# A change to a kernel

A Trainium2 kernel in raw Bass. Each change is traced through the code before it is run; then its result is given, and at the end why.

## The inputs

From the reference program:

~~~python
D_MODEL = 1024
BATCH = 1
SEQ = 2048
DEPTH = 1
EXPAND = 2
D_MIX = EXPAND * D_MODEL
D_CONV = D_MIX // 2
D_GMLP = D_MIX - D_CONV
CONV_GROUPS = 8
CONV_GROUP_DIM = D_CONV // CONV_GROUPS
GMLP_HEADS = 8
GMLP_HEAD_DIM = D_GMLP // GMLP_HEADS
CONV_WIDTH = 31
CONV_HALF = CONV_WIDTH // 2
CHUNK = 128
EPS = 1e-6
D_IN = 3 * D_CONV + 3 * D_GMLP
SPLITS = (D_CONV, 2 * D_CONV, 3 * D_CONV, 3 * D_CONV + D_GMLP, 3 * D_CONV + 2 * D_GMLP)
_first_inputs = first_inputs
_narrow_inputs = first_inputs
D_MIX_2 = D_MODEL
HYENA_WIDTH = D_MIX_2 // 2
POOL_WIDTH = D_MIX_2 - HYENA_WIDTH
HYENA_ORDER = 2
N_DIRECTIONS = 2
SHORT_CONV = 3
FILTER_EMB = 33
FILTER_BANDS = (FILTER_EMB - 1) // 2
FILTER_HIDDEN = 64
FAST_DECAY_PCT = 0.3
SLOW_DECAY_PCT = 1.5
DECAY_TARGET = 1e-2
POOL_WINDOWS = (2, 4, 8, 16)
POOL_GROUP = POOL_WIDTH // len(POOL_WINDOWS)
HYENA_IN = (HYENA_ORDER + 1) * HYENA_WIDTH
PROJ_WIDTH = HYENA_IN + HYENA_WIDTH + 2 * POOL_WIDTH
GRID_W = 64
ATT_HEADS = 8
def setup_inputs(seed=0):
    out = dict(first_inputs(seed))
    for name, value in second_inputs(seed + 1).items():
        if name != "x":
            out[name + "_2"] = value
    for name, value in third_inputs(seed + 2).items():
        if name != "x":
            out[name + "_3"] = value
    return out
def setup_inputs(seed=0):
    import zlib
    import numpy as np
    out = dict(_drawn_inputs(seed))
    spreads = {}
    factors = {'b_out_3': 8.0}
    for name, (base, spread) in spreads.items():
        noise = np.random.default_rng([zlib.crc32(name.encode()), seed]).standard_normal(out[name].shape)
        drawn = base * np.exp(spread * noise) if base else spread * noise
        out[name] = __import__('jax').numpy.asarray(drawn.astype(out[name].dtype))
    for name, factor in factors.items():
        out[name] = (out[name] * factor).astype(out[name].dtype)
    return out
~~~

## The kernel

This version passes the check below. Parts that the changes do not touch are left out, as marked.

~~~python
import math
from contextlib import ExitStack
import numpy as np
import concourse.bass as bass
from concourse import mybir
F32 = mybir.dt.float32
F32R = mybir.dt.float32r
ACT = mybir.ActivationFunctionType
ALU = mybir.AluOpType
AXX = mybir.AxisListType.X
S_LEN = 2048
D = 1024
# ... lines 13 to 17 left out
class Sig:
    def __init__(self, c, sem, step, n):
        self.c, self.sem, self.step, self.n, self.at = c, sem, step, n, {}
    def up(self, ev):
        self.n[0] += self.step
        if self.c.counting:
            assert ev not in self.at, ev
            self.at[ev] = self.n[0]
        assert self.at[ev] == self.n[0], ev
        return self.sem, self.step
# ... lines 28 to 31 left out
    def end(self):
        return self.sem, max(self.at.values(), default=0)
class Count:
    def wait_ge(self, sem, value):
        return self
    def then_inc(self, sem, value):
        return self
# ... lines 39 to 45 left out
        self.c, self.banks = c, banks
        self.restart()
        self.bank, self.before = {}, {}
# ... lines 49 to 53 left out
        self.before[key] = self.held.get(b)
# ... lines 55 to 59 left out
def make_context(nc, ctx, A):
    c = K()
    c.nc, c.A, c.counting = nc, A, True
    c.sigs, c.more_banks = [], []
    def sig(name, on=None, step=1):
        if on is None:
            s = Sig(c, ctx.enter_context(nc.semaphore(name)), step, [0])
        else:
            s = Sig(c, on.sem, step, on.n)
        c.sigs.append(s)
        return s
    def dsig(name, on=None):
        return sig(name, on, 16)
    c.sig, c.dsig = sig, dsig
    c.NF = 52688
    c.pair = ctx.enter_context(nc.sbuf_tensor("pair", [128, 2, 128], mybir.dt.int32))
    c.zb = ctx.enter_context(nc.sbuf_tensor("zeros", [128, 512], mybir.dt.bfloat16))
    base = (int(nc.sbuf_base) + 31) // 32 * 32
    c.P = [ctx.enter_context(nc.psum_tensor(f"ps{i}", [128, 512], F32)) for i in range(8)]
    c.banks = Banks(c, c.P)
# ... lines 80 to 85 left out
    def view(name, off, *dims, r=False):
        n = 1
        for d in dims:
            n *= d
        assert off + n <= c.NF, (name, off, dims)
        v = nc.alloc_sbuf_tensor_at(name, [128, n], F32R if r else F32, offset=base + 4 * off, align_bytes=4)[:, :]
        if len(dims) == 2:
            return v.rearrange("p (a b) -> p a b", b=dims[1])
        if len(dims) == 3:
            return v.rearrange("p (a b c) -> p a b c", b=dims[1], c=dims[2])
        return v
    c.view = view
    c.ident = view("ident", take(128), 128)
    c.ones = view("ones", take(128), 128)
# ... lines 100 to 102 left out
    c.base = c.top
# ... lines 104 to 113 left out
    c.by_act, c.by_dve = sig("bank_read_by_act"), sig("bank_read_by_dve")
# ... lines 115 to 123 left out
    return c.by_act[key] if key in c.by_act.at else c.by_dve[key]
def take_bank(e, c, key, banks=None):
    banks = banks or c.banks
    p = banks.take(key)
    before = banks.before[key]
    if before is not None:
        e.wait_ge(*emptied(c, before))
    return p
# ... lines 132 to 134 left out
class Stream:
    def __init__(self, c, blk, off, ring, tiles, ahead):
        self.c, self.blk, self.ring, self.tiles = c, blk, ring, tiles
        self.raw = c.view(f"wraw_{blk}", off, 2, 1024)
        self.H = c.view(f"wsplit_{blk}", off + 2048, ring, 2048, r=True)
# ... lines 140 to 156 left out
    def high(self, e, n):
# ... lines 158 to 165 left out
    def cols(self, e, p, n, tb, pieces=range(8)):
# ... lines 167 to 173 left out
    def rows(self, e, out, n, i):
        c, s = self.c, n % self.ring
        tb, j = i // 4, (i % 4) * 128
# ... lines 177 to 184 left out
def out_half(e, c, p, KT, yh, yl, WO, h, before=None):
# ... lines 186 to 193 left out
def rsqrt(e, c, out, in_, scale, chain, ev):
    e.activation(out, in_, ACT.Ln, scale=scale, bias=c.eps[:in_.shape[0], :]).then_inc(*chain.up((ev, 0)))
    e.wait_ge(*chain[ev, 0])
    return e.activation(out, out, ACT.Exp, scale=-0.5).then_inc(*chain.up((ev, 1)))
def transform_constants():
# ... lines 199 to 216 left out
    k["k_wk"] = wk
    wa = np.zeros((128, 2, 128))
    wb = np.zeros((128, 2, 128))
    for e in range(2):
        wa[e::2, e, :] = wk[:64]
# ... lines 222 to 228 stand in the diff
    for b in range(32):
        for q in range(2):
            j = 2 * b + q
            re, im = slice(64 * q, 64 * q + 32), slice(64 * q + 32, 64 * q + 64)
            if j:
                th = TWO_PI * ((n2 * (j + 128 * k2)) % 4096) / 4096
                cs, sn = np.cos(th), np.sin(th)
                wx[re, b, 0, q], wx[im, b, 0, q] = cs, sn
                wx[re, b, 1, q], wx[im, b, 1, q] = -sn, cs
                wi[0, q, :, b, q, 0, :], wi[1, q, :, b, q, 0, :] = cs.T, -sn.T
# ... lines 239 to 242 left out
            wx[re, 0, 0, 0, 0] = 1.0
            wx[re, 0, 1, 0, 0] = alt
            wi[0, 0, 0, 0, 0, 0, :] = 1.0
            wi[1, 0, 0, 0, 0, 0, :] = alt
            for v in range(1, 32):
                f = 128 * v if v < 16 else 64 + 128 * (v - 16)
                row, cc = (re, 0) if v < 16 else (im, 1)
                th = TWO_PI * ((n * f) % 4096) / 4096
                wx[row, 0, 0, 0, v] = np.cos(th)
# ... lines 252 to 263 stand in the diff
    ang = f32(2.0 * math.pi) * np.arange(L, dtype=f32)[:, None] / f32(L)
    bands = np.linspace(1e-4, 15, 16, dtype=f32)[None, :]
    z = np.concatenate([t, np.cos(bands * ang), -np.sin(bands * ang)], axis=-1).astype(f32)
    i = np.arange(64)
    tf = np.stack([32 * i + n for n in range(32)])
    tb = np.stack([2048 - n - 32 * i for n in range(32)])
    k["k_z"] = np.concatenate([z[tf.reshape(-1)].T, z[np.minimum(tb, L - 1).reshape(-1)].T], 0)
# ... lines 271 to 279 stand in the diff
            if q < w // 2:
                ec[g, q] = w / (q + w // 2)
# ... lines 282 to 286 left out
def window_constants():
    win = np.zeros((2, 4, 16, 3, 32), np.float32)
# ... lines 289 to 325 left out
    L = c.b1 = K()
    R0, R2, view, take = c.R0, c.R2, c.view, c.take
    param_cols(c)
    L.ss, L.rstd = view("b1_ss", take(16), 16), view("b1_rstd", take(16), 16)
    L.ms, L.cs = view("b1_ms", take(16), 16), view("b1_cs", take(8), 8)
    L.rows = [view(f"b1_x{i}", R0 + 16384 + i * 1024, 1024) for i in range(16)]
    L.wa = view("w_ada", R0, 4, 8, 512)
    L.xt = [view(f"x_t{tb}", o, 8, 512) for tb, o in enumerate((R2 + 10240, R2 + 14336, R0 + 16384, R0 + 24576))]
    L.wg = [view(f"w_gate{q}", R2 + 1024 * q, 8, 128) for q in range(2)]
# ... lines 335 to 337 left out
    L.W = Stream(c, 1, R2, 4, tiles, lambda n: 2 if n > 40 and n % 2 else 1)
    L.srow = view("ada_row", R2 + 8192, 2048)
    L.grow, L.brow = view("gate_row_sb", R2 + 10240, 1024), view("gate_bias", R2 + 11264, 1024)
    L.tmp = view("ht_tmp", R2 + 6144, 4, 512)
    L.junk = view("b1_junk", R2 + 6144, 1024)
    L.praw = view("par_raw", R2 + 8192, 4, 128)
    o = R2 + 10240
    L.AP = [view("conv_in0", o, 2080), view("conv_in1", o + 2080, 2080)]
    L.CV = view("conv_acc", o + 4160, 2048)
    L.sgt = view("b1_sig", o + 6208, 2, 512)
    L.ost = view("b1_ost", o + 7232, 2, 512)
    L.bst = view("v_stats", take(384), 16, 24)
    L.mv, L.rs = view("v_mv", take(32), 16, 2), view("v_rs", take(16), 16)
    L.s2 = view("x1_ss", take(32), 2, 16)
    L.WO = view("wo1", R0, 16, 2048, r=True)
    L.woraw = view("wo1_raw", R2 + 12288, 4, 1024)
    L.LD = view("o1_ld", R2, 4, 1024)
    L.BT, L.wsT = view("sg_bias", R2 + 4096, 8, 128), view("w_s_t", R2 + 5120, 8, 128)
    L.fg, L.gate = view("final_g", R2 + 6144, 1024), view("gate_b", R2 + 7168, 1024)
    p = [R2 + 8192, R2 + 12288]
    L.yh = [view(f"o1_yh{q}", p[q], 2, 1024, r=True) for q in range(2)]
    L.yl = [view(f"o1_yl{q}", p[q] + 2048, 2, 1024, r=True) for q in range(2)]
    L.sq = [view(f"o1_sq{q}", p[q] + 1024, 1024) for q in range(2)]
    L.red = [view(f"o1_red{q}", p[q] + 3072, 256) for q in range(2)]
    L.mu = [view(f"o1_mu{q}", p[q] + 3328, 128) for q in range(2)]
    L.rsd = [view(f"o1_rsd{q}", p[q] + 3456, 128) for q in range(2)]
    L.X, L.CB = view("o1_x", R2 + 16384, 1024), [L.LD[:, 0, :], view("o1_conv", R2 + 17408, 1024)]
    L.T = [view(f"o1_t{q}", p[q], 1024) for q in range(2)] * 8
    L.T[15] = L.CB[1]
    L.sq0 = view("o1_sq_first", p[0] + 2048, 1024)
    L.GR = c.nc.dram_tensor("gate_row", (1024,), F32, kind="Internal").ap()
    L.VR = c.nc.dram_tensor("v_rows", (S_LEN, D), F32, kind="Internal").ap()
    L.slots, n = [], 0
    for ch in range(8):
        L.slots += [("w", n), ("w", n + 1)]
        for tb in range(4):
# ... lines 374 to 378 left out
        for tb in range(4):
# ... lines 380 to 385 left out
    L.conv, jobs = {}, []
    for at, s in enumerate(L.slots):
        many = {"glu": 4, "a": 4, "gate": 4, "bg": 2, "u": 2, "v": 6, "conv": 62}.get(s[0], 0)
        L.conv[at], jobs = jobs[:many], jobs[many:]
        if s[0] == "conv":
            jobs = [(s[1], h, j) for h in range(2) for j in range(31)]
    L.conv_rest = jobs
    L.ostr, L.sgr, L.sg_user = {}, {}, {}
# ... lines 394 to 401 left out
    L.ost_at = {n: s for s, n in L.ostr.items()}
    sig, dsig = c.sig, c.dsig
    L.par_zero, L.par_ld, L.par_tr = sig("par_zero"), dsig("par_ld"), sig("par_turned")
    L.x_ld = [dsig(f"x_ld{q}") for q in range(4)]
    L.ost_out = [dsig(f"b1_out{q}", L.x_ld[q]) for q in range(2)]
    L.wa_ld = [dsig(f"w_ada_ld{q}") for q in range(2)]
    L.brow_ld = dsig("gate_bias_ld")
    L.stat, L.scaled = sig("b1_row_stats"), sig("b1_rows_scaled")
    L.ada, L.ms_done = sig("ada_done"), sig("ada_shift_scale")
    L.gate_st = dsig("gate_row_st")
    L.pads = sig("conv_pads")
    L.conv_step = sig("conv_step")
    L.cv_out = [dsig(f"conv_out{h}") for h in range(2)]
    L.ws_ld = [dsig(f"w_scale_ld{q}", s) for q, s in enumerate(L.wa_ld + [L.brow_ld, L.gate_st])]
    L.bn = sig("v_stats_done")
    L.wo_ld = [dsig(f"wo_ld{r}") for r in range(4)]
    L.wo_hi, L.wo_lo_dve, L.wo_lo_pool = sig("wo_hi"), sig("wo_lo_dve"), sig("wo_lo_pool")
    c.wo_ld, c.wo_hi, c.wo_lo_dve, c.wo_lo_pool = L.wo_ld, L.wo_hi, L.wo_lo_dve, L.wo_lo_pool
    L.mv_done, L.o_ld, L.c_ld = sig("v_mean_var"), [dsig(f"o1_ld{q}") for q in range(4)], dsig("o1_const_ld")
    L.o_act, L.o_dve, L.o_pool, L.o_pe = sig("o1_act"), sig("o1_dve"), sig("o1_pool"), sig("o1_pe")
    L.x_in = [dsig(f"x_in{q}", s) for q, s in enumerate(L.cv_out + L.o_ld[2:4])]
    L.cv_ld = [L.o_ld[0], dsig("o1_conv_ld", L.brow_ld)]
    L.xin, L.x1_st = dsig("o1_x_ld"), dsig("x1_st")
def b1_sp(e, c):
    L, A = c.b1, c.A
# ... lines 427 to 475 left out
    L = c.b1
# ... lines 477 to 484 left out
    L = c.b1
# ... lines 486 to 491 left out
    L = c.b1
    e.dma_start(L.CB[i % 2].rearrange("p (k t) -> p k t", k=8), by_channels(c.Y[0:8], i)).then_inc(*L.cv_ld[i % 2].up(("conv", i)))
def b1_gate_load(e, c, i):
    L = c.b1
    e.dma_start(L.LD[:, 1, :].rearrange("p (k t) -> p k t", k=8), by_channels(c.GD[0:8], i)).then_inc(*L.o_ld[1].up(i))
def b1_v_load(e, c, i):
    L = c.b1
    e.dma_start(L.LD[:, 2, :], L.VR[i * 128:(i + 1) * 128, :]).then_inc(*L.o_ld[2].up(i))
def b1_u_load(e, c, i):
    L = c.b1
    e.dma_start(L.LD[:, 3, :].rearrange("p (k t) -> p k t", k=8), by_channels(c.Y[8:16], i)).then_inc(*L.o_ld[3].up(i))
def b1_out_sp(e, c):
    L = c.b1
# ... lines 505 to 536 left out
    L = c.b1
    return [c.proj[1, 46, ("v", 14)], c.w_lo[1, 47], c.by_act["v", 46, 3, 14], L.bn[3, 14, 1], L.cv_out[0][7], L.cv_out[1][7],
            L.ost_out[0].end(), L.ost_out[1].end(), L.wo_lo_dve[1, 10], L.wo_lo_pool[1, 11]]
def b1_act(e, c):
    L, A, col = c.b1, c.A, c.col
# ... lines 542 to 557 left out
    def factors(h):
        e.wait_ge(*L.stat["sq", 8 * h + 7])
        hs = slice(8 * h, 8 * h + 8)
# ... lines 561 to 601 left out
        elif s[0] in ("glu", "bg"):
# ... lines 603 to 610 left out
        elif s[0] in ("gate", "v"):
# ... lines 612 to 691 left out
def b1_out_act(e, c):
# ... lines 693 to 695 left out
    def high(i):
# ... lines 697 to 703 left out
    def result(i):
        s, T = L.s2[:, 0, i:i + 1], L.T[i]
# ... lines 706 to 841 left out
def b1_first_dve(e, c, i):
# ... lines 843 to 847 left out
    elif i == 6:
        e.wait_ge(*L.c_ld["ws"])
        for g in range(2):
            e.wait_ge(*L.o_pe["sum", g])
            for j in range(4):
                h = 4 * g + j
                done = c.by_dve.up(("sum", g)) if j == 3 else L.o_dve.up(("bt", h))
# ... lines 855 to 880 left out
def b1_norm_dve(e, c, i):
# ... lines 882 to 895 left out
    for h in range(8):
        g, j = h // 4, h % 4
        done = c.by_dve.up(("sp", i, g)) if j == 3 else L.o_dve.up(("vb", i, h))
# ... lines 899 to 1076 left out
def b1_last_out(e, c):
# ... lines 1078 to 1080 left out
    for k in range(16):
# ... lines 1082 to 1088 left out
        ks = slice((k % 8) * 128, (k % 8) * 128 + 128)
# ... lines 1090 to 1161 left out
def b2_layout(c):
# ... lines 1163 to 1210 left out
    B = c.b1
# ... lines 1212 to 1225 left out
    L.yg, L.T, L.junk = view("o2_gated", R0 + 40960, 512), view("o2_t", R0 + 41472, 1024), view("o2_junk", R0 + 42496, 512)
    L.sq, L.pg = view("o2_sq", R0 + 47104, 1024), view("post_g", R0 + 48128, 1024)
    L.X = view("o2_x", R0 + 49152, 2, 1024)
    L.sm = view("o2_sum", c.base, 2, 128)
# ... lines 1230 to 1232 left out
def o2_signals(c):
    L, B, H = c.b2, c.b1, c.hy
# ... lines 1235 to 1241 stand in the diff
    L = c.b1
    return [L.o_pe["out", 15, 1], L.o_act["rstd2", 1], L.o_dve["x1", 15], L.o_pool["x", 15], L.x1_st[15]]
def mlp_loads(c):
    L, A = c.b2, c.A
    out = []
    for h in range(2):
        out.append((L.WF[33 * h:33 * h + 33, 0, 64 * h:64 * h + 64], A["filt_w1_2"][0]))
        out.append((L.WF[64 * h:64 * h + 64, 1, 64 * h:64 * h + 64], A["filt_w2_2"][0]))
        out.append((L.WF[64 * h:64 * h + 64, 2, 64 * h:64 * h + 64], A["filt_w3_2"][0]))
# ... lines 1251 to 1253 left out
def b2_sp(e, c):
    L, A = c.b2, c.A
    for s in L.slots:
# ... lines 1257 to 1285 left out
        elif s[0] == "short":
# ... lines 1287 to 1290 left out
            for n, (dst, src) in enumerate(mlp_loads(c)):
                e.dma_start(dst, src, allow_slow_non_contiguous=True).then_inc(*L.m_ld.up(n))
        elif s[0] == "p" and s[2] == 11:
            hy_first_loads(e, c, s[3])
# ... lines 1295 to 1301 stand in the diff
            e.dma_start(L.Z[0:66, :], A["k_z"][:, (m + 1) * 512:(m + 2) * 512]).then_inc(*L.z_ld0.up(m + 1))
def b2_act(e, c):
    L, B = c.b2, c.b1
    for s in L.slots:
# ... lines 1306 to 1312 left out
        elif s[0] == "u":
# ... lines 1314 to 1320 left out
            e.activation(L.B[g % 2][:, 8 + tb * 512:8 + (tb + 1) * 512], c.banks[s][:, :], ACT.Copy).then_inc(*c.by_act.up(s))
# ... lines 1322 to 1336 left out
        elif s[0] == "p":
            kind, n, q, tb = s
            e.wait_ge(*c.proj[2, n, tb])
            if tb == 0:
                e.wait_ge(*(L.taps[q - 2, 2] if q >= 2 else L.pads["short", 3]))
            e.activation(L.B[q % 2][:, 1 + tb * 512:1 + (tb + 1) * 512], c.banks[s][:, :], ACT.Copy).then_inc(*c.by_act.up(s))
# ... lines 1343 to 1348 stand in the diff
            if layer == 0 and m:
                e.wait_ge(*L.g_st[m - 1])
            e.activation(L.H, L.V, ACT.Sin).then_inc(*L.mlp_act.up(s[1]))
            if layer == 2:
                e.wait_ge(*L.mlp_act[s[1]])
                e.dma_start(L.GG[:, m * 512:(m + 1) * 512], L.H).then_inc(*L.g_st.up(m))
        elif s[0] == "turn":
# ... lines 1356 to 1358 left out
            for jg in range(4):
                e.wait_ge(*L.turned[n, jg] if jg < 3 else L.turned[n])
                e.activation(L.ST[:, 512 * jg:512 * jg + 512], c.banks["turn", n, jg][:, :], ACT.Copy).then_inc(*c.by_act.up(("turn", n, jg)))
            if n == 11:
                hy_big_load(e, c, False)
def b2_dve(e, c):
# ... lines 1365 to 1375 left out
    ps = c.col("pool_scale_2")
# ... lines 1377 to 1466 left out
def b2_pe(e, c):
# ... lines 1468 to 1472 left out
    for s in L.slots:
        if s[0] in ("u", "zh", "p", "zp"):
# ... lines 1475 to 1481 left out
            if kind == "zp":
                p = take_bank(e, c, ("pw", g, tb))
                e.wait_ge(*L.pw_ld[0])
                e.wait_ge(*L.pool_step[g, "end"])
                e.matmul(p[:, :], L.pw[:, g, :], L.B[g % 2][:, 8 + tb * 512:8 + (tb + 1) * 512], start=True, stop=True) \
                    .then_inc(*L.mixed.up((g, tb)))
        elif s[0] == "mlp":
            u, layer = s[1], s[1] % 3
            p = take_bank(e, c, ("mlp", u))
            if u == 0:
                e.wait_ge(*L.m_ld.end())
            kk = 128 if layer else 66
            e.wait_ge(*(L.mlp_act[u - 1] if layer else L.z_ld0[u // 3]))
            e.matmul(p[:, :], L.WF[0:kk, layer, :], (L.H if layer else L.Z)[0:kk, :], start=True, stop=True).then_inc(*L.mlp_pe.up(u))
        elif s[0] == "turn":
# ... lines 1497 to 1500 left out
            for jg in range(4):
                p = take_bank(e, c, ("turn", n, jg))
                e.wait_ge(*L.taps[n, 2])
                for jj in range(4):
                    t = e.transpose(p[:, jj * 128:(jj + 1) * 128], tv[:, :, 4 * jg + jj], c.ident)
                t.then_inc(*L.turned.up((n, jg) if jg < 3 else n))
JOBS = [(0, 0), (0, 1), (1, 0), (1, 1), (0, 2), (0, 3), (1, 2), (1, 3)]
def hy_layout(c):
    L = c.hy = K()
    view, sig, dsig = c.view, c.sig, c.dsig
    o = [c.R0]
    def al(n):
        o[0] += n
        return o[0] - n
    L.G = view("hy_g", al(2048), 32, 64)
# ... lines 1516 to 1537 stand in the diff
def flat(v):
    return v.rearrange("p a b -> p (a b)")
def hy_phases(f):
    f("kgen", 0)
    f("da", 0)
    f("kspec", 0)
    f("kgen", 1)
    for i in range(8):
        f("db", i)
# ... lines 1547 to 1555 left out
    f("ainv", 7)
def hy_first_loads(e, c, tb):
# ... lines 1558 to 1571 stand in the diff
    L = c.hy
# ... lines 1573 to 1587 stand in the diff
    if i >= 2:
        e.wait_ge(*L.dr_add[i - 2])
    e.dma_start(L.dr[0:1, i % 2, :], c.A["hyena_d_2"][0, od:od + 1, ch * 128:(ch + 1) * 128]).then_inc(*L.dr_ld.up(i))
def hy_big_load(e, c, inverse):
    L, A = c.hy, c.A
    if not inverse:
        e.wait_ge(*c.proj[2, 23, 3])
        e.wait_ge(*c.w_lo[2, 23])
        e.dma_start(flat(L.WX[:, :, :]), A["k_wx"]).then_inc(*L.wx_ld.up(0))
    else:
        e.dma_start(flat(L.WI[:, :, :]), A["k_wi"]).then_inc(*L.wi_ld.up(0))
def hy_sp(e, c):
# ... lines 1600 to 1611 stand in the diff
                e.wait_ge(*L.b_ld[g][i - 1])
        for g in range(2, 4):
            e.wait_ge(*c.by_act["bi", i, 2 * g + 1])
            hy_b_store(e, c, i, g, L.b_st2)
    def k_load(i):
        e.wait_ge(*L.pe["wk", i, 7])
        e.wait_ge(*L.k_st[i, 3])
        for g in range(4):
            e.dma_start(L.KT[:, 8 * g:8 * g + 8, :], L.SH[0][8 * g:8 * g + 8, :, :].rearrange("b q n -> q b n")) \
                .then_inc(*L.k_ld[g].up(i))
    def d_load(i):
        if i:
            e.wait_ge(*L.pe["binv", i - 1, 7])
        e.wait_ge(*L.a_st[i, 3])
        for g in range(4):
            e.dma_start(L.DD[:, 8 * g:8 * g + 8, :], L.SH[1][8 * g:8 * g + 8, :, :].rearrange("b q n -> q b n")) \
                .then_inc(*L.a_ld[g].up(i))
# ... lines 1629 to 1636 stand in the diff
        if i == 7:
            o2_more_loads(e, c)
            b_store(7)
            o2_last_loads(e, c)
        if i:
            e.wait_ge(*c.by_dve["ai", i - 1, 3])
# ... lines 1643 to 1654 stand in the diff
        if i:
            e.wait_ge(*L.pe["ainv", i - 1, 3])
        hy_b_stored(e, c, i)
        rows = L.SH[2].rearrange("b q n -> (b q) n").rearrange("(p m) n -> p m n", m=32)
        for g in range(4):
            e.dma_start(L.T2[:, 8 * g:8 * g + 8, :], rows[:, 8 * g:8 * g + 8, :]).then_inc(*L.b_ld[g].up(i))
# ... lines 1661 to 1664 left out
def hy_b_store(e, c, i, g, done):
    L = c.hy
    e.dma_start(L.SH[2][8 * g:8 * g + 8, :, :].rearrange("b q n -> q b n"), L.AK[:, 8 * g:8 * g + 8, :]).then_inc(*done.up((i, g)))
# ... lines 1668 to 1671 left out
def hy_act(e, c):
# ... lines 1673 to 1685 left out
    def phase(name, i):
        od, ch = JOBS[i]
        cs = slice(ch * 128, (ch + 1) * 128)
        if name == "kgen":
            ak_free(i, "kgen")
            for g in range(8):
                e.wait_ge(*L.pe["wk", i, g])
                e.activation(flat(L.AK[:, 4 * g:4 * g + 4, :]), c.banks["wk", i, g][:, :], ACT.Copy).then_inc(*c.by_act.up(("wk", i, g)))
            rows = L.SH[0].rearrange("b q n -> (b q) n").rearrange("(p m) n -> p m n", m=32)
# ... lines 1695 to 1697 left out
            for g in range(4):
                e.wait_ge(*c.by_act["wk", i, 2 * g + 1])
                e.dma_start(rows[:, 8 * g:8 * g + 8, :], L.AK[:, 8 * g:8 * g + 8, :]).then_inc(*L.k_st.up((i, g)))
            if i == 0:
                hy_big_load(e, c, True)
            if i < 7:
                d_row(i + 1)
# ... lines 1705 to 1724 stand in the diff
                if i:
                    e.wait_ge(*L.prod[i - 1, g])
                p, ks = c.banks["ks", i, g], slice(4 * g, 4 * g + 4)
                for h in range(2):
# ... lines 1729 to 1735 stand in the diff
                e.wait_ge(*L.pe["binv", i, g])
                e.activation(flat(L.AK[:, 4 * g:4 * g + 4, :]), c.banks["bi", i, g][:, :], ACT.Copy).then_inc(*c.by_act.up(("bi", i, g)))
            if i:
                for g in range(4):
                    e.wait_ge(*L.b_ld[g][i - 1])
# ... lines 1741 to 1743 left out
        elif name == "ainv" and od == 1 and ch < 2:
            e.wait_ge(*c.by_dve["ai", i, 3])
            e.dma_start(c.GD[4 + ch], L.U[:, i % 2, :]).then_inc(*L.y_st[ch % 2].up(i))
    hy_phases(phase)
def hy_dve(e, c):
    L = c.hy
    def phase(name, i):
        od, ch = JOBS[i]
        if name == "kgen":
# ... lines 1753 to 1777 stand in the diff
                if i:
                    e.wait_ge(*L.prod[i - 1, g])
                p, ks = c.banks["ks", i, g], slice(4 * g, 4 * g + 4)
                for h in range(2):
# ... lines 1782 to 1790 stand in the diff
        elif name == "db":
            e.wait_ge(*L.kfix[i, 2])
            for g in range(8):
                kr, ki = flat(L.KR[:, 4 * g:4 * g + 4, :]), flat(L.KI[:, 4 * g:4 * g + 4, :])
# ... lines 1795 to 1802 stand in the diff
            e.wait_ge(*L.g_ld[i])
            if od == 0:
                e.wait_ge(*L.pe["da", i, 1, 3])
            for jg in range(4):
                js = slice(jg * 512, (jg + 1) * 512)
                e.wait_ge(*L.pe["ainv", i, jg])
                e.tensor_tensor(L.U[:, i % 2, js], c.banks["ai", i, jg][:, :], L.GT[:, js], ALU.mult).then_inc(*c.by_dve.up(("ai", i, jg)))
    hy_phases(phase)
def hy_pool(e, c):
    L = c.hy
# ... lines 1813 to 1820 stand in the diff
    L = c.hy
    od, ch = JOBS[i]
    cs = slice(ch * 128, (ch + 1) * 128)
    e.wait_ge(*L.gen_ld.end())
    for g in range(8):
        p = take_bank(e, c, ("kg", i, g))
        for j in range(4):
            for h in range(2):
                rr = slice(64 * h, 64 * h + 64)
                t = e.matmul(p[rr, j * 128:(j + 1) * 128], L.G[rr, 4 * g + j, :], L.WP[rr, od, cs], start=True, stop=True)
# ... lines 1831 to 1836 stand in the diff
        if name == "kgen":
            if i:
                hy_filter(e, c, i)
            else:
                e.wait_ge(*L.ld.end())
            for g in range(8):
                p = take_bank(e, c, ("wk", i, g))
                e.wait_ge(*(c.by_dve["kg", i, g] if g else L.dr_add[i]))
                e.matmul(p[:, :], L.WK, flat(L.KT[:, 4 * g:4 * g + 4, :]), start=True, stop=True).then_inc(*L.pe.up(("wk", i, g)))
        elif name == "kspec":
            for g in range(8):
                p = take_bank(e, c, ("ks", i, g))
                e.wait_ge(*L.k_ld[g // 2][i])
# ... lines 1850 to 1877 stand in the diff
                e.wait_ge(*L.prod[i, g])
                if i == 0 and g == 0:
                    e.wait_ge(*L.wi_ld[0])
                for j in range(4):
                    bk = 4 * g + j
                    t = e.matmul(p[:, j * 128:(j + 1) * 128], L.WI[:, bk, :], L.DD[:, bk, :], start=True, stop=True)
                t.then_inc(*L.pe.up(("binv", i, g)))
        elif name == "ainv":
            for g in range(4):
                e.wait_ge(*L.b_ld[g][i])
            for jg in range(4):
                p = take_bank(e, c, ("ai", i, jg))
                for e_ in range(2):
                    n2 = 16 * e_ + 4 * jg
                    t = e.matmul(p[:, :], L.WAI[:, e_, :], flat(L.T2[:, n2:n2 + 4, :]), start=e_ == 0, stop=e_ == 1)
                t.then_inc(*L.pe.up(("ainv", i, jg)))
# ... lines 1894 to 1897 left out
def o2_early_loads(e, c):
    L, H = c.b2, c.hy
    e.wait_ge(*H.pe["ks", 7, 7])
    for k in range(3):
        o2_weights(e, c, k)
    e.wait_ge(*H.a_st[7, 3])
    for q in range(2):
        e.wait_ge(*H.y_st[q].end())
        e.dma_start(L.UT[0][:, q, :], c.GD[4 + q]).then_inc(*L.u_ld.up(q))
def o2_more_loads(e, c):
    L, H = c.b2, c.hy
# ... lines 1909 to 1911 left out
def o2_last_loads(e, c):
    L, H = c.b2, c.hy
# ... lines 1914 to 1928 left out
def o2_sp(e, c):
    L, H, A = c.b2, c.hy, c.A
# ... lines 1931 to 1939 left out
    def x_ld(i):
# ... lines 1941 to 1955 left out
def o2_act(e, c):
# ... lines 1957 to 1960 left out
    def pooled(i, part):
# ... lines 1962 to 1971 left out
        for r in range(2):
            y = L.YP[r].rearrange("p k (n j) -> p j k n", j=16)[:, i, :, :]
            hs = slice(512 + 256 * r, 768 + 256 * r)
# ... lines 1975 to 2019 left out
def o2_dve(e, c):
    L = c.b2
    def gate(i):
# ... lines 2023 to 2026 left out
        for r in range(2):
            e.wait_ge(*L.z_ld[r][1])
            z = L.ZT[r].rearrange("p q (n j) -> p j q n", j=16)[:, i, :, :]
            hs = slice(256 * r, 256 * r + 256)
# ... lines 2031 to 2034 left out
    def low_pooled(i):
        b = i % 2
        for r in range(2):
            y = L.YP[r].rearrange("p k (n j) -> p j k n", j=16)[:, i, :, :]
            hs = slice(512 + 256 * r, 768 + 256 * r)
# ... lines 2040 to 2051 left out
    def both(i, h):
        st, hs = L.st[:, i % 2, :], slice(512 * h, 512 * h + 512)
# ... lines 2054 to 2108 left out
def o2_pe(e, c):
# ... lines 2110 to 2124 left out
    for i in range(16):
# ... lines 2126 to 2129 left out
        for h in range(2):
            pair = take_bank(e, c, ("out2", i, h), L.hb)
            for g in range(2):
                p = pair[g]
                for k in range(4 * g, 4 * g + 4):
# ... lines 2135 to 2137 left out
                    ks = slice(k * 128, (k + 1) * 128)
# ... lines 2139 to 2151 left out
def b3_layout(c):
# ... lines 2153 to 2155 left out
    def al(n):
        at[0] += n
        return at[0] - n
# ... lines 2159 to 2206 left out
    H, B1, B2 = c.hy, c.b1, c.b2
    L.w_ld, L.row_ld = [dsig(f"w3_ld{i}") for i in range(4)], [dsig(f"x2_ld{i}") for i in range(2)]
    L.hi, L.lo, L.done = sig("w3_hi"), sig("w3_lo"), sig("b3_projected")
# ... lines 2210 to 2214 left out
    L.ost_st = [dsig(f"b3_ost_st{i}", c.ost_out[i]) for i in range(3)]
    L.f_a, L.f_d = sig("forget_by_act"), sig("forget_by_dve")
# ... lines 2217 to 2223 stand in the diff
    L.ch_pe, L.ch_dve, L.fin_a, L.fin_p, L.fin_d = sig("chain_pe"), sig("chain_dve"), sig("fin_act"), sig("fin_pe"), sig("fin_dve")
    L.wo_ld, L.wo_hi, L.wo_lo = [dsig(f"wo3_ld{i}", L.w_ld[i]) for i in range(4)], sig("wo3_hi"), sig("wo3_lo")
    L.c3_ld, L.y_ld, L.x_ld = dsig("o3_const_ld", B1.wa_ld[1]), [dsig(f"o3_y_ld{i}") for i in range(2)] + [dsig("o3_y_ld2", L.row_ld[0])], [dsig(f"o3_x_ld{i}") for i in range(3)]
# ... lines 2227 to 2229 left out
def b3_order(L):
# ... lines 2231 to 2391 left out
    end = max(max(pre), max(post)) + 1
# ... lines 2393 to 2439 left out
def levels(L, n):
    tb, hd, d, h_ = L.units[n]
    s, out = n % 2, []
    for B, X in ((128, L.X[0]), (64, L.X[1]), (32, L.X[2])):
        h = B // 2
        qs, ks = (slice(h, B), slice(0, h)) if d == 0 else (slice(0, h), slice(h, B))
# ... lines 2446 to 2462 left out
def b3_sp(e, c):
# ... lines 2464 to 2485 left out
    def visit(v):
        pr, groups, g0, g1 = L.visits[v]
# ... lines 2488 to 2508 left out
    def visit_values(v, g):
        pr, groups, g0, g1 = L.visits[v]
        s, cs = v % 2, slice(pr * 128, (pr + 1) * 128)
        for t in (0, 2):
            stored((g // 2, "v", pr // 2, t))
        for j in range(4):
            src = c.VA[256 * g:256 * (g + 1), cs].rearrange("(r x) n -> r x n", x=64)[:, COL0[j]:COL0[j] + 32, :]
            e.dma_start(L.V[:, s, 4 * (g - g0) + j, :], src).then_inc(*L.v_ld[s].up((v, g, j)))
    def bias_ld(pr):
# ... lines 2518 to 2521 left out
        for h in range(2):
            for a in range(4):
                for pat in range(3):
                    src = bass.AP(L.RD.tensor, ((2 * pr + h) * 15 + a) * 128 + 48 - 8 * pat, [[1, 16], [128, 12], [1, 32]])
# ... lines 2526 to 2801 left out
def b3_dve(e, c):
# ... lines 2803 to 2824 left out
    def unit(u):
# ... lines 2826 to 2840 left out
        elif kind in ("aq", "ak"):
# ... lines 2842 to 2848 left out
            else:
                for a in range(2):
                    sl = slice(256 * a, 256 * a + 256)
                    done = c.by_dve.up(u) if a else L.a_dve.up(("aq", tb, i))
# ... lines 2853 to 2870 left out
    def element(n):
# ... lines 2872 to 2889 left out
        end = v3(bb, 128)[:, :, 127:128].to_broadcast([128, 2, 128])
# ... lines 2891 to 2899 left out
    def state(n):
        tb, hd, d, h = L.units[n]
        e.wait_ge(*L.r_pe[n, "kv"])
        for j in range(2):
# ... lines 2904 to 2906 left out
            done = c.by_dve.up(("kv", n)) if j else L.r_dve.up((n, "s"))
# ... lines 2908 to 3374 left out
~~~

## The check

Each version is built for the chip and then run in the instruction-level simulator with its race detector on. The run must end, and the outputs must be finite and agree with the reference within bounds. A version can fail by a data race, a semaphore race, a deadlock, NaN or inf, wrong values, a read of memory that it has not written, or a refusal by the build. The simulator fills memory that was never written with NaN and refuses most reads of bytes that still belong to an earlier tile. The race detector takes semaphore waits and drains, with what follows from them, as order. Queue order serves between TensorE's matmuls and transposes, except in the row-tile case below; on another engine it does not order a compute instruction's write after an earlier compute instruction's read, whatever the distance. It also counts as data races, when nothing orders them, two engines on one PSUM bank and 32-partition quadrant, reads included; two matmuls from different row tiles of one tiling mode into one bank and quadrant; and two Pool instructions in which different Q7 cores both read or both write the same 16 partitions, the cores being counted from each operand's start partition. A wait on an engine's compute instruction covers its earlier compute instructions. Most reads of SBUF or PSUM bytes last written under another tensor's name are refused, padding included.

## Change 1, to the kernel above

~~~diff
--- before.py
+++ after.py
@@ -222,7 +222,7 @@
         wb[:, e, e::2] = wai
     k["k_wa"] = wa.reshape(128, 256)
     k["k_wai"] = wb.reshape(128, 256)
-    wx = np.zeros((128, 32, 3, 2, 32))
+    wx = np.zeros((128, 32, 2, 2, 32))
     wi = np.zeros((2, 2, 32, 32, 2, 2, 32))
     n2 = np.arange(32)[:, None]
     k2 = np.arange(32)[None, :]
@@ -252,12 +252,8 @@
                 wx[row, 0, 1, 0, v] = -np.sin(th)
                 wi[0, 0, v, 0, 0, cc, :] = 2 * np.cos(th)
                 wi[1, 0, v, 0, 0, cc, :] = -2 * np.sin(th)
-    wx[:, :, 2] = wx[:, :, 0]
-    k["k_wx"] = wx.reshape(128, 6144)
+    k["k_wx"] = wx.reshape(128, 4096)
     k["k_wi"] = wi.reshape(128, 4096)
-    sg = np.ones((128, 1))
-    sg[0:64] = -1.0
-    k["k_sg"] = sg
     L = S_LEN
     f32 = np.float32
     t = np.linspace(0.0, 1.0, L, dtype=f32)[:, None]
@@ -271,9 +267,9 @@
     max_decay = math.log(1e-2) / 0.3
     min_decay = math.log(1e-2) / 1.5
     deltas = np.linspace(min_decay, max_decay, 512, dtype=f32)
-    dec = np.exp(-t * np.abs(deltas)[None, :]).astype(f32)
-    dec = np.concatenate([dec, np.zeros((1, 512), f32)], 0)
-    k["k_dec"] = np.concatenate([dec[tf.T], dec[tb.T]], 0)
+    ends = np.append(t[:, 0], f32(100.0))
+    k["k_time"] = -np.concatenate([ends[tf.T], ends[tb.T]], 0)
+    k["k_rate"] = np.broadcast_to(np.abs(deltas), (128, 512))
     ec = np.ones((4, 16))
     for g, w in enumerate((2, 4, 8, 16)):
         for q in range(8):
@@ -1235,7 +1231,7 @@
     dsig = c.dsig
     L.wo_ld = [dsig(f"wo2_ld{k}", s) for k, s in enumerate(c.wo_ld + B.o_ld)]
     L.u_ld, L.z_ld, L.yp_ld = dsig("y2_u_ld", H.u_ld[0]), [dsig(f"y2_z_ld{r}", H.a_ld[r]) for r in range(2)], [dsig(f"y2_p_ld{r}", H.a_ld[2 + r]) for r in range(2)]
-    L.pg_ld, L.x_ld = dsig("post_g_ld", H.dec_ld[1]), [dsig("o2_x_ld0", B.xin), dsig("o2_x_ld1", H.dec_ld[0])]
+    L.pg_ld, L.x_ld = dsig("post_g_ld"), [dsig("o2_x_ld0", B.xin), dsig("o2_x_ld1")]
     L.x2_st = [dsig(f"x2_st{r}", H.b_ld[r]) for r in range(2)]
     c.more_banks += [L.hb, L.tb, L.sb]
 def b1_done(c):
@@ -1295,7 +1291,6 @@
         elif s[0] == "taps" and s[1] == 11:
             e.wait_ge(*L.taps[11, 2])
             hy_u_load(e, c, 0)
-            hy_dec_load(e, c, 0, range(4, 8))
         elif s[0] == "mlp" and s[1] % 3 == 1 and s[1] < 9:
             m = s[1] // 3
             e.wait_ge(*L.mlp_pe[3 * m])
@@ -1343,6 +1338,12 @@
             if q == 11 and tb == 0:
                 e.wait_ge(*L.g_st[3])
                 hy_d_row(e, c, 0)
+            if q == 11 and tb == 1:
+                e.wait_ge(*c.hy.ld.end())
+                e.wait_ge(*L.taps[10, 2])
+                hy_decay(e, c, 0, range(4))
+            if q == 11 and tb == 3:
+                hy_decay(e, c, 0, range(4, 8))
         elif s[0] == "mlp":
             m, layer = s[1] // 3, s[1] % 3
             e.wait_ge(*L.mlp_dve[s[1], "clip"])
@@ -1516,22 +1517,24 @@
     L.KT, L.AK = view("hy_kt", al(4096), 32, 128), view("hy_ak", al(4096), 32, 128)
     L.KR, L.KI = view("hy_kr", al(4096), 32, 128), view("hy_ki", al(4096), 32, 128)
     L.AD, L.DD, L.T2 = view("hy_ad", al(4096), 32, 128), view("hy_dd", al(4096), 32, 128), view("hy_t2", al(4096), 32, 128)
-    L.WX, L.WI = view("hy_wx", al(6144), 32, 192), view("hy_wi", al(4096), 32, 128)
+    L.WX = view("hy_wx", al(4096), 32, 128)
+    high = [view(f"hy_dec{4 + q}", al(512), 512) for q in range(4)]
+    L.WI = view("hy_wi", al(4096), 32, 128)
     L.WP, L.DEC = view("hy_wp", al(1024), 2, 512), [view(f"hy_dec{q}", al(512), 512) for q in range(2)]
     L.U, L.GT = view("hy_u", al(4096), 2, 2048), view("hy_gate", al(2048), 2048)
     al(64)
+    L.rate = view("hy_rate", c.base, 512)
     L.WK, L.WA, L.WAI = view("hy_wk", al(128), 128), view("hy_wa", al(256), 2, 128), view("hy_wai", al(256), 2, 128)
-    L.dr, L.sg = view("hy_d", al(256), 2, 128), view("hy_sign", al(1), 1)
-    L.DEC += [view(f"hy_dec{2 + q}", al(512), 512) for q in range(2)]
+    L.dr, L.time = view("hy_d", al(256), 2, 128), view("hy_time", al(32), 32)
+    L.DEC += [view(f"hy_dec{2 + q}", al(512), 512) for q in range(2)] + high
     L.SH = [c.nc.dram_tensor(f"sh{i}", (32, 128, 128), F32, kind="Internal").ap() for i in range(3)]
     L.gen_ld, L.ld, L.wx_ld, L.wi_ld = dsig("hy_gen_ld", c.b2.m_ld), dsig("hy_const_ld", c.b1.wa_ld[0]), dsig("hy_big_ld"), dsig("hy_wi_ld", c.b1.c_ld)
-    L.dr_ld, L.dec_ld, L.dr_add = dsig("hy_d_ld"), [dsig(f"hy_dec_ld{r}") for r in range(2)] + [dsig("hy_dec_ld2", c.b1.cv_out[1]), dsig("hy_dec_ld3", c.b1.wa_ld[1])], sig("hy_d_added")
+    L.dr_ld, L.dr_add, L.dec = dsig("hy_d_ld"), sig("hy_d_added"), sig("hy_decay")
     B = c.b1
     L.k_st, L.k_ld = dsig("k_shuffle_st", B.x_ld[0]), [dsig(f"k_shuffle_ld{g}", B.o_ld[g]) for g in range(4)]
     L.a_st, L.a_ld = dsig("a_shuffle_st", B.x_ld[1]), [dsig(f"a_shuffle_ld{g}") for g in range(4)]
     L.b_st, L.b_ld = dsig("b_shuffle_st", B.x_ld[2]), [dsig(f"b_shuffle_ld{g}") for g in range(4)]
     L.b_st2 = dsig("b_shuffle_st_sp", L.ld)
-    L.dec2_ld = dsig("hy_dec_high_ld", L.gen_ld)
     L.kfix = sig("k_fixed")
     L.u_ld, L.g_ld, L.y_st = [dsig(f"hy_u_ld{r}") for r in range(2)], dsig("hy_gate_ld"), [dsig("hy_y_st0", B.x_ld[3]), dsig("hy_y_st1", B.x1_st)]
     L.pe, L.kr, L.prod = sig("hy_pe"), sig("hy_k_copies"), sig("hy_product")
@@ -1558,14 +1561,13 @@
     L, A, P = c.hy, c.A, c.b2
     if tb == 0:
         e.wait_ge(*P.g_st[3])
-        for n, (dst, src) in enumerate([(L.WK, A["k_wk"]), (flat(L.WA), A["k_wa"]), (flat(L.WAI), A["k_wai"]), (L.sg, A["k_sg"])]):
+        for n, (dst, src) in enumerate([(L.WK, A["k_wk"]), (flat(L.WA), A["k_wa"]), (flat(L.WAI), A["k_wai"]), (L.rate, A["k_rate"]), (L.time, A["k_time"])]):
             e.dma_start(dst, src).then_inc(*L.ld.up(n))
     elif tb == 1:
         e.wait_ge(*P.taps[10, 2])
         for h in range(2):
             e.dma_start(L.WP[64 * h:64 * h + 64, :, :], A["filt_w_out_2"][0].rearrange("k (o d n) -> k o d n", o=2, d=2)[:, :, h, :]) \
                 .then_inc(*L.gen_ld.up(("wp", h)))
-        hy_dec_load(e, c, 0, range(4))
         e.wait_ge(*c.proj[2, 23, 0])
         e.dma_start(flat(L.G[:, :, :]), P.GG).then_inc(*L.gen_ld.up("g"))
 def hy_u_load(e, c, i):
@@ -1573,15 +1575,15 @@
     if i >= 2:
         e.wait_ge(*L.y_st[JOBS[i - 2][1] % 2][i - 2])
     e.dma_start(L.U[:, i % 2, :], c.GD[8 + JOBS[i][1]]).then_inc(*L.u_ld[i % 2].up(i))
-def hy_dec_load(e, c, i, groups):
-    L, A = c.hy, c.A
+def hy_decay(e, c, i, groups):
+    L = c.hy
     cs = slice(JOBS[i][1] * 128, (JOBS[i][1] + 1) * 128)
     for g in groups:
-        n = 8 * i + g
-        if i or g >= 4:
-            e.wait_ge(*c.by_dve["kg", max(i - 1, 0), g - 4 if not i else g + 4 if i == 1 else g])
-        e.dma_start(L.DEC[n % 4].rearrange("p (a b) -> p a b", b=128), A["k_dec"][:, 4 * g:4 * g + 4, cs]) \
-            .then_inc(*L.dec_ld[n % 4].up(n))
+        if i:
+            e.wait_ge(*c.by_dve["kg", i - 1, g])
+        for j in range(4):
+            t = e.activation(L.DEC[g][:, j * 128:(j + 1) * 128], L.rate[:, cs], ACT.Exp, scale=L.time[:, 4 * g + j:4 * g + j + 1])
+        t.then_inc(*L.dec.up((i, g)))
 def hy_d_row(e, c, i):
     L = c.hy
     od, ch = JOBS[i]
@@ -1600,12 +1602,6 @@
     L, A = c.hy, c.A
     def u_load(i):
         hy_u_load(e, c, i)
-    def dec_load(i, groups):
-        hy_dec_load(e, c, i, groups)
-    def dec_high_load(i):
-        e.wait_ge(*L.a_st[i - 1, 3])
-        cs = slice(JOBS[i][1] * 128, (JOBS[i][1] + 1) * 128)
-        e.dma_start(L.AD[:, 16:32, :], A["k_dec"][:, 16:32, cs]).then_inc(*L.dec2_ld.up(i))
     def b_store(i):
         if i:
             for g in range(4):
@@ -1629,8 +1625,6 @@
     u_load(1)
     k_load(0)
     d_load(0)
-    dec_load(1, range(4))
-    dec_high_load(1)
     k_load(1)
     for i in range(8):
         od, ch = JOBS[i]
@@ -1643,12 +1637,8 @@
         else:
             e.wait_ge(*c.b2.st_out[11])
         e.dma_start(L.GT[:, :], c.GD[8 + 4 * (od + 1) + ch]).then_inc(*L.g_ld.up(i))
-        if i < 6:
-            dec_load(i + 2, range(4))
         if 1 <= i < 7 and JOBS[i + 1][0] == 0:
             u_load(i + 1)
-        if i < 6:
-            dec_high_load(i + 2)
         if i < 7:
             b_store(i)
             d_load(i + 1)
@@ -1705,20 +1695,18 @@
         elif name == "da":
             if i:
                 e.wait_ge(*L.a_st[i - 1, 3])
-            for e_ in range(2):
-                for jg in (1, 3):
-                    n2 = 16 * e_ + 4 * jg
-                    e.wait_ge(*L.pe["da", i, e_, jg])
-                    e.activation(flat(L.AD[:, n2:n2 + 4, :]), c.banks["da", i, e_, jg][:, :], ACT.Copy).then_inc(*c.by_act.up(("da", i, e_, jg)))
             rows = L.SH[1].rearrange("b q n -> (b q) n").rearrange("(p m) n -> p m n", m=32)
-            if i:
-                for g in range(4):
-                    e.wait_ge(*L.a_ld[g][i - 1])
-            for g in range(4):
-                e_, jg = g // 2, 2 * (g % 2)
-                e.wait_ge(*c.by_dve["da", i, e_, jg])
-                e.wait_ge(*c.by_act["da", i, e_, jg + 1])
-                e.dma_start(rows[:, 8 * g:8 * g + 8, :], L.AD[:, 8 * g:8 * g + 8, :]).then_inc(*L.a_st.up((i, g)))
+            for g in range(8):
+                n2 = 4 * g
+                e.wait_ge(*L.pe["da", i, g // 4, g % 4])
+                e.activation(flat(L.AD[:, n2:n2 + 4, :]), c.banks["da", i, g // 4, g % 4][:, :], ACT.Copy).then_inc(*c.by_act.up(("da", i, g // 4, g % 4)))
+                if i < 7:
+                    hy_decay(e, c, i + 1, [g])
+                if g % 2:
+                    if i:
+                        e.wait_ge(*L.a_ld[g // 2][i - 1])
+                    e.wait_ge(*c.by_act["da", i, g // 4, g % 4])
+                    e.dma_start(rows[:, n2 - 4:n2 + 4, :], L.AD[:, n2 - 4:n2 + 4, :]).then_inc(*L.a_st.up((i, g // 2)))
         elif name == "kspec":
             for g in range(1, 8, 2):
                 e.wait_ge(*L.pe["ks", i, g])
@@ -1729,7 +1717,7 @@
                     hs = slice(64 * h, 64 * h + 64)
                     e.activation(flat(L.KR[hs, ks, :]), p[0:64, :], ACT.Copy).then_inc(*L.kr.up((i, g, "re", h)))
                     done = c.by_act.up(("ks", i, g)) if h else L.kr.up((i, g, "im", h))
-                    e.activation(flat(L.KI[hs, ks, :]), p[64:128, :], ACT.Copy).then_inc(*done)
+                    e.activation(flat(L.KI[hs, ks, :]), p[64:128, :], ACT.Copy, scale=-1.0 if h else 1.0).then_inc(*done)
         elif name == "binv":
             ak_free(i, "binv")
             for g in range(8):
@@ -1753,25 +1741,14 @@
             if i:
                 e.wait_ge(*L.pe["ks", i - 1, 7])
             for g in range(8):
-                n = 8 * i + g
-                e.wait_ge(*(L.dec2_ld[i] if i and g >= 4 else L.dec_ld[n % 4][n]))
-                decay = flat(L.AD[:, 4 * g:4 * g + 4, :]) if i and g >= 4 else L.DEC[n % 4]
+                e.wait_ge(*L.dec[i, g])
                 e.wait_ge(*L.pe["kg", i, g])
-                e.tensor_tensor(flat(L.KT[:, 4 * g:4 * g + 4, :]), c.banks["kg", i, g][:, :], decay, ALU.mult) \
+                e.tensor_tensor(flat(L.KT[:, 4 * g:4 * g + 4, :]), c.banks["kg", i, g][:, :], L.DEC[g], ALU.mult) \
                     .then_inc(*c.by_dve.up(("kg", i, g)))
                 if g == 0:
                     e.wait_ge(*c.by_dve["kg", i, 0])
                     e.wait_ge(*L.dr_ld[i])
                     e.tensor_tensor(L.KT[0:1, 0, :], L.KT[0:1, 0, :], L.dr[0:1, i % 2, :], ALU.add).then_inc(*L.dr_add.up(i))
-        elif name == "da":
-            if i:
-                e.wait_ge(*L.a_st[i - 1, 3])
-                e.wait_ge(*c.by_dve["kg", i, 7])
-            for e_ in range(2):
-                for jg in (0, 2):
-                    n2 = 16 * e_ + 4 * jg
-                    e.wait_ge(*L.pe["da", i, e_, jg])
-                    e.tensor_copy(flat(L.AD[:, n2:n2 + 4, :]), c.banks["da", i, e_, jg][:, :]).then_inc(*c.by_dve.up(("da", i, e_, jg)))
         elif name == "kspec":
             for g in range(0, 8, 2):
                 e.wait_ge(*L.pe["ks", i, g])
@@ -1782,9 +1759,12 @@
                     hs = slice(64 * h, 64 * h + 64)
                     e.tensor_copy(flat(L.KR[hs, ks, :]), p[0:64, :]).then_inc(*L.kfix.up((i, g, "re", h)))
                     done = c.by_dve.up(("ks", i, g)) if h else L.kfix.up((i, g, "im", h))
-                    e.tensor_copy(flat(L.KI[hs, ks, :]), p[64:128, :]).then_inc(*done)
+                    if h:
+                        e.tensor_scalar(flat(L.KI[hs, ks, :]), p[64:128, :], -1.0, None, ALU.mult).then_inc(*done)
+                    else:
+                        e.tensor_copy(flat(L.KI[hs, ks, :]), p[64:128, :]).then_inc(*done)
             e.wait_ge(*c.by_dve["ks", i, 6])
-            e.tensor_copy(L.KR[64:65, 0, :], L.KI[64:65, 0, :]).then_inc(*L.kfix.up((i, 0)))
+            e.tensor_copy(L.KR[64:65, 0, :], L.KI[0:1, 0, :]).then_inc(*L.kfix.up((i, 0)))
             e.wait_ge(*L.kfix[i, 0])
             e.memset(L.KI[64:65, 0, :], 0.0).then_inc(*L.kfix.up((i, 1)))
             e.memset(L.KI[0:1, 0, :], 0.0).then_inc(*L.kfix.up((i, 2)))
@@ -1795,8 +1775,10 @@
                 if g % 2:
                     e.wait_ge(*c.by_act["ks", i, g])
                 e.wait_ge(*L.pe["db", i, g])
-                e.tensor_tensor(kr, c.banks["db1", i, g][:, :], kr, ALU.mult).then_inc(*c.by_dve.up(("db1", i, g)))
-                e.scalar_tensor_tensor(ki, c.banks["db2", i, g][:, :], L.sg[:, 0:1], ki, ALU.mult, ALU.mult).then_inc(*c.by_dve.up(("db2", i, g)))
+                p, dd = c.banks["db", i, g], flat(L.DD[:, 4 * g:4 * g + 4, :])
+                e.tensor_tensor(kr, p[:, :], kr, ALU.mult).then_inc(*L.kfix.up((i, g, "rr")))
+                e.tensor_tensor(dd[64:128, :], p[0:64, :], ki[0:64, :], ALU.mult).then_inc(*L.kfix.up((i, g, "ri")))
+                e.tensor_tensor(dd[0:64, :], p[64:128, :], ki[64:128, :], ALU.mult).then_inc(*c.by_dve.up(("db", i, g)))
         elif name == "ainv":
             if i == 7:
                 o2_weights_low(e, c)
@@ -1813,8 +1795,8 @@
     def phase(name, i):
         if name == "db":
             for g in range(8):
-                e.wait_ge(*c.by_dve["db2", i, g])
-                e.tensor_tensor(flat(L.DD[:, 4 * g:4 * g + 4, :]), flat(L.KR[:, 4 * g:4 * g + 4, :]), flat(L.KI[:, 4 * g:4 * g + 4, :]),
+                e.wait_ge(*c.by_dve["db", i, g])
+                e.tensor_tensor(flat(L.DD[:, 4 * g:4 * g + 4, :]), flat(L.KR[:, 4 * g:4 * g + 4, :]), flat(L.DD[:, 4 * g:4 * g + 4, :]),
                                 ALU.add).then_inc(*L.prod.up((i, g)))
     hy_phases(phase)
 def hy_filter(e, c, i):
@@ -1831,6 +1813,15 @@
         t.then_inc(*L.pe.up(("kg", i, g)))
 def hy_pe(e, c):
     L = c.hy
+    def first(i, g):
+        e_, jg = g // 4, g % 4
+        if g == 0:
+            if JOBS[i][0] == 0:
+                e.wait_ge(*L.u_ld[i % 2][i])
+            else:
+                e.wait_ge(*c.by_dve["ai", i - 2, 3])
+        p = take_bank(e, c, ("da", i, e_, jg))
+        e.matmul(p[:, :], L.WA[:, e_, :], L.U[:, i % 2, jg * 512:(jg + 1) * 512], start=True, stop=True).then_inc(*L.pe.up(("da", i, e_, jg)))
     def phase(name, i):
         od, ch = JOBS[i]
         cs = slice(ch * 128, (ch + 1) * 128)
@@ -1850,28 +1841,24 @@
                 if i == 0 and g == 0:
                     e.wait_ge(*L.wx_ld[0])
                 for j in range(4):
-                    t = e.matmul(p[:, j * 128:(j + 1) * 128], L.WX[:, 4 * g + j, 0:128], L.KT[:, 4 * g + j, :], start=True, stop=True)
+                    t = e.matmul(p[:, j * 128:(j + 1) * 128], L.WX[:, 4 * g + j, :], L.KT[:, 4 * g + j, :], start=True, stop=True)
                 t.then_inc(*L.pe.up(("ks", i, g)))
-        elif name == "da":
-            if od == 0:
-                e.wait_ge(*L.u_ld[i % 2][i])
-            else:
-                e.wait_ge(*c.by_dve["ai", i - 2, 3])
-            for e_ in range(2):
-                for jg in range(4):
-                    p = take_bank(e, c, ("da", i, e_, jg))
-                    e.matmul(p[:, :], L.WA[:, e_, :], L.U[:, i % 2, jg * 512:(jg + 1) * 512], start=True, stop=True) \
-                        .then_inc(*L.pe.up(("da", i, e_, jg)))
+        elif name == "da" and i == 0:
+            for g in range(8):
+                first(0, g)
         elif name == "db":
             for g in range(8):
-                p1 = take_bank(e, c, ("db1", i, g))
-                p2 = take_bank(e, c, ("db2", i, g))
+                p = take_bank(e, c, ("db", i, g))
                 e.wait_ge(*L.a_ld[g // 2][i])
                 for j in range(4):
-                    bk, ps = 4 * g + j, slice(j * 128, (j + 1) * 128)
-                    e.matmul(p1[:, ps], L.WX[:, bk, 0:128], L.DD[:, bk, :], start=True, stop=True)
-                    t = e.matmul(p2[:, ps], L.WX[:, bk, 64:192], L.DD[:, bk, :], start=True, stop=True)
+                    bk = 4 * g + j
+                    t = e.matmul(p[:, j * 128:(j + 1) * 128], L.WX[:, bk, :], L.DD[:, bk, :], start=True, stop=True)
                 t.then_inc(*L.pe.up(("db", i, g)))
+                if i < 7 and g >= 2:
+                    first(i + 1, g - 2)
+            if i < 7:
+                first(i + 1, 6)
+                first(i + 1, 7)
         elif name == "binv":
             for g in range(8):
                 p = take_bank(e, c, ("bi", i, g))
@@ -2217,7 +2204,7 @@
     L.r_pe, L.r_act, L.r_dve, L.r_pool = sig("rec_pe"), sig("rec_act"), sig("rec_dve"), sig("rec_pool")
     L.qe_st, L.kv_st, L.o_st = [dsig(f"chain_q_st{i}") for i in range(4)], [dsig(f"chain_kv_st{i}") for i in range(2)], [dsig(f"rec_o_st{i}") for i in range(2)]
     L.vis_ld, L.v_ld = [dsig(f"att_ld{i}", H.b_ld[i]) for i in range(2)], [dsig(f"att_v_ld{i}", H.k_ld[i]) for i in range(2)]
-    L.sg_ld, L.y_st = [dsig(f"att_gate_ld{i}", H.b_ld[2 + i]) for i in range(2)], [dsig(f"att_y_st{i}", H.dec_ld[i]) for i in range(2)]
+    L.sg_ld, L.y_st = [dsig(f"att_gate_ld{i}", H.b_ld[2 + i]) for i in range(2)], [dsig(f"att_y_st{i}", s) for i, s in enumerate((c.b2.pg_ld, c.b2.x_ld[1]))]
     L.a_pe, L.a_act, L.a_dve, L.b_pe, L.b_dve = sig("att_pe"), sig("att_act"), sig("att_dve"), sig("bias_flipped"), sig("bias_masked")
     L.ch_ld = [dsig(f"chain_ld{i}", s) for i, s in enumerate(L.ost_st + [L.row_ld[1]] + H.a_ld + H.u_ld)]
     L.ry_st = [dsig(f"rec_y_st{i}", s) for i, s in enumerate(H.k_ld[2:4] + [H.g_ld, c.ost_out[3]])]
~~~

### Trace

**Step 1. The hunks in order.**
- Constants: `k_wx` goes from 6144 to 4096 columns. `k_sg` and `k_dec` go. `k_time` [128,32] and `k_rate` [128,512] come.
- `o2_signals`: `pg_ld` and `x_ld[1]` get semaphores of their own.
- `b2_sp`: one `hy_dec_load` is dropped. `b2_act`: `hy_decay` is called at q 11, tb 1 and tb 3.
- `hy_layout`: WX shrinks, four DEC tiles fill the freed 2048 words, `rate` sits at `c.base`, `time` replaces `sg`. The `dec_ld` and `dec2_ld` signals go and `dec` comes.
- `hy_first_loads`: five constant loads. `hy_decay` makes DEC with ACT Exp.
- `hy_sp`: decay loads removed.
- `hy_act`: all eight da evacuations and the next job's decay; KI's lower half is negated.
- `hy_dve`: decay operand, da phase removed, the KR/KI fix, a new product.
- `hy_pool`: the sum reads DD.
- `hy_pe`: `first` puts job i+1's da matmuls into db of job i; one db bank per group.
- `b3`: `att_y_st` rides on `pg_ld` and `x_ld[1]`.

**Step 2. Does the product keep its signs?** Old: upper rows re·Kr − im·Ki, lower rows im·Kr + re·Ki. New: KI rows 0:64 hold +Ki and rows 64:128 hold −Ki. `dd[64:128] = p[0:64]*ki[0:64]` is re·Ki, and `dd[0:64] = p[64:128]*ki[64:128]` is −im·Ki. Pool adds KR·p. The values are equal. Each multiply has one PSUM input and one SBUF input, so the one-PSUM-input rule of the Trainium skill's PSUM page holds.

**Step 3. Packed bin.** Row 64 of block 0 must get the alternating sum in KR. KI[64] is now negative, so the copy reads `L.KI[0:1, 0, :]`, the positive copy. The DVE wait on `by_dve["ks", i, 6]` covers the earlier group-0 writes, and `kfix[i, 0]` orders the memset of KI[0:1] after the copy. The values are right.

**Step 4. Decay values.** Column 4g+j of `time` is −t for n = 4g+j. `tb` reaches 2048, where `ends` is 100; the smallest rate is about 3.07, so exp(−307) is 0 in fp32, as the old zero row was. `rate[:, cs]` picks the job's 128 channels. That agrees with `k_dec`.

**Step 5. Space.** WX 4096 plus 4·512 is 6144, as before, so WI and later views up to `dr` stay. From R0 the total is 51168 words (51137 before). The passing view `o2_x` already ends at R0+51200, so this fits. Who uses `c.base` late in the second block is left out, apart from `o2_sum`. DEC[4..7] are written at tb 3 after `e.wait_ge(*c.proj[2, n, tb])`; the b2 buffers underneath are left out.

**Step 6. Semaphores.** Two own semaphores go (`hy_dec_ld0`, `hy_dec_ld1`) and three come (`hy_decay`, `post_g_ld`, `o2_x_ld1`): one more. The total cannot be formed from the printed lines. ACT's new wait on `hy.ld.end()` precedes every `b_st2` increment, which waits on a later ACT event.

**Step 7. DEC reuse.** For job i+1, `hy_decay` waits `by_dve["kg", i, g]` before overwriting DEC[g], and DVE waits `L.dec[i, g]` before reading. For i+1 = 1 the kg(0) multiplies are DVE's first phase. This closes.

**Step 8. AD on ACT.** Group g writes AD; the store of groups g−1 and g waits `by_act["da", i, ...]`, and `a_st[i - 1, 3]` guards the rewrite. The wait on the last a_st count covers all four stores. This closes.

**Step 9. DD rewritten in place.** DVE writes DD group g after `pe["db", i, g]`, the last PE read of that group. Pool waits `by_dve["db", i, g]`, and binv waits `prod`. This closes too.

**Step 10. Can PE meet the waits of `first` where it now stands?** The old da ran in its own phase. Now `first(i + 1, g - 2)` is issued inside db of job i, at g = 2.

Trip i = 0: `first(1, 0)` has `JOBS[1] = (0, 1)`, so it waits `u_ld[1][1]`. SP issues `u_load(1)` before its loop. This passes.

Trip i = 1: `first(2, 0)` has `JOBS[2] = (1, 0)`, so it runs `e.wait_ge(*c.by_dve["ai", i - 2, 3])`, i.e. `ai, 0, 3`. That event belongs to DVE's ainv 0, which waits `L.pe["ainv", 0, jg]`. So PE must have issued ainv 0 before it reaches db 1.

**Step 11. Where is ainv 0 in PE's order?** All engines walk `hy_phases`. The printed lines are `for i in range(8):`, then `f("db", i)` as the first statement of the body, then nine lines left out, then `f("ainv", 7)` at the indentation of the function, outside the loop. An ainv of job i in its own trip would need no separate tail call. The tail call fits ainv of job i−1 in trip i, which puts ainv 0 in trip 1, after db 1. The old da(2) could follow it in that same trip, so the old order was satisfiable. The nine lines themselves are not shown, so this rests on the tail call.

With that order, PE stops in db 1 after three groups, waiting for `ai, 0, 3`. DVE finishes those groups and waits for `pe["db", 1, 3]`, which stands behind PE's wait; its ainv 0 is a later phase as well. Nothing moves PE.

**Step 12. Is there a second case of the same kind?** Trip i = 3: `first(4, 0)` waits `u_ld[0][4]`. SP issues it in its loop trip 3, after `by_dve["ai", 2, 3]`, and `hy_u_load` also waits `y_st` of job 2. Under the shifted order ainv 2 comes after db 3, so this wait would close a cycle too.

**Step 13. Banks in the interleave.** In trip 0 the takes run db0, db1, db2, da0, db3, da1 and so on. If banks are taken in rotation over eight, da4 needs da0 emptied by ACT, so ACT's da 1 must precede binv 0. The old SP code, with `dec_high_load(i + 2)` on `a_st[i+1]` ahead of `b_store(i)`, is consistent with that. The order itself is left out.

**Step 14. Weighing.** Arithmetic, signs, space and the DEC, AD and DD orders hold. What stands is the wait on `ai, i-2, 3` pulled forward into db of job i−1, ahead of the ainv phase that satisfies it if ainv runs one trip late, as `f("ainv", 7)` indicates. That cycle holds on every schedule. The forecast is a deadlock in job 1's db phase; the doubt lies in the unseen phase lines.

Verdict before the run: it deadlocks (chance of passing: 35 in 100).

### Result

The version failed with a data race.

~~~text
RaceCondition: Single-core race (core 0)
WRITE(sh1) without proper synchronization with prior op READ(sh1) that updates a_shuffle_ld2 to 16, but this WRITE only waited on a_shuffle_ld2 >= 0. Both are SDMA packets (numbered per (queue, engine) ring, over the whole run, in the order their producers registered them): prior is packets on HWDGE queue of SP (qSPDynamicHW) engines 0,1,2,3,4,5,6,7,8,9,10,11,12,13,14,15 (#312 on engine 0); current is packets on HWDGE queue of Activation (qActDynamicHW) engines 0,1,2,3,4,5,6,7,8,9,10,11,12,13,14,15 (#157 on engine 0): different DMA queues, and nothing but a waited semaphore orders packets acro [cut]
Prior Instruction I-25458 :  SP DMACopy out=[dt.float32@hy_dd_186_set+2048:[[4096, 128], [128, 8], [1, 128]]] in=[dt.float32@sh1_set+262144:[[128, 128], [16384, 8], [1, 128]]] queue=qSPDynamicHW mode=Copy oob_is_err=True cce_op=AluOpType.bypass single_packet=False ant_dge_precooked=True  update:S[a_shuffle_ld2]+=16
Current Instruction I-29907 : ACT DMACopy wait:S[bank_read_by_act]>=324 out=[dt.float32@sh1_set:[[4096, 128], [1, 1024]]] in=[dt.float32@hy_ad_185_set:[[4096, 128], [1, 1024]]] queue=qActDynamicHW mode=Copy oob_is_err=True cce_op=AluOpType.bypass single_packet=False ant_dge_precooked=True  update:S[x_ld1]+=16
Prior Instruction Traceback:
  File 
~~~

## Trying a fix

The current instruction is ACT's `a_st` store: `sh1` from offset 0, 1024 elements per row of 4096, read from the start of `hy_ad`. That is g = 1, store group 0. The prior one is SP's `d_load` read at 262144 = 16 * 16384, so `b` rows 16:24, group 2, which takes `a_shuffle_ld2` to 16: job 0, so the store is job 1's. The store walks (p m) and writes 8 of every 32 rows, in all 32 blocks; each load reads 8 whole blocks. So every store overwrites part of what each of the four loads reads. The change replaced the old wait on all four with `e.wait_ge(*L.a_ld[g // 2][i - 1])`, which covers load 0 only. A repair needs all four before the first store; ACT's later stores then inherit them. The printed `b_ld` loops already wait on all four.

~~~diff
--- before.py
+++ after.py
@@ -1704,6 +1704,7 @@
                     hy_decay(e, c, i + 1, [g])
                 if g % 2:
-                    if i:
-                        e.wait_ge(*L.a_ld[g // 2][i - 1])
+                    if i and g == 1:
+                        for q in range(4):
+                            e.wait_ge(*L.a_ld[q][i - 1])
                     e.wait_ge(*c.by_act["da", i, g // 4, g % 4])
                     e.dma_start(rows[:, n2 - 4:n2 + 4, :], L.AD[:, n2 - 4:n2 + 4, :]).then_inc(*L.a_st.up((i, g // 2)))
~~~

Job i's first `sh1` store now follows all four loads of job i-1. `d_load` issues those four with no wait between them, so the added waits need nothing more from SP than the wait on load 0 did, and no count or space changes. The remaining risk is a hidden second fault: `first(2, 0)` waits for `ai, 0, 3` inside db 1, which deadlocks if the left-out phase lines put ainv 0 later, as is likely. That weighs heavily. Chance of passing: 54 in 100.

The patched version passed the check.

The run confirms the race fix: with all four waits ahead of job i's first store, the check passes (it was not run on a chip). The patch cures the fault: it ends the unsafe overlap of the first store with loads 2 and 3, and of the second with load 3. ACT's copies and decay for groups 2 to 7 stand behind the same waits. The forecast guessed at left-out phase lines when it called a deadlock in db 1 likely. The run ended, so that reading of the order was wrong. No other printed place needs mending.

## Why change 1 failed

The deciding rule is on the Trainium skill's DMA page: the order a kernel can rely on between DMAs is a waited completion semaphore. Here the loads run on SP's queue and the stores on ACT's, so no ring order helps. Before the change, ACT waited for all four loads ahead of every store.

The PE path does not replace that. The first store needs `first(1, 0)` and `first(1, 1)`, which PE issues after db groups 2 and 3, when it has waited on `a_ld` 0 and 1 only. By the same count the second store would still miss load 3 (not run). A chip could be harmed too: load 2 could pick up job 1's rows.

The trace in hindsight. Step 8 went wrong. It checked the AD side (`by_act`, `a_st[i - 1, 3]`) and closed without asking who still reads the DRAM rows being overwritten. The removed loop over `e.wait_ge(*L.a_ld[g][i - 1])` was the clue, and the printed `rows` rearrange beside the slice in `d_load` shows that stores and loads cut `sh1` in different ways.

Steps 11, 12 and 14 went wrong too: they predicted cycles through `by_dve["ai", i - 2, 3]` and `u_ld[0][4]`. The waits that step 10 lists are real; the cycles rested on inferring the phase order from `f("ainv", 7)` standing outside the loop. The patched version keeps `first` and both waits and ends its run, so neither cycle exists. The printed lines did not establish the order.

To carry over. When a change narrows "wait for all loads, then store" to one load per store in a DRAM shuffle, work out which rows each store and each load touch. A transposing layout can make every store overlap every load.
